# A change to a kernel

A Trainium2 kernel in Tile. Each change is traced through the code before it is run; then its result is given, and at the end why.

## The inputs

From the reference program:

~~~python
D_MODEL = 2048
BATCH = 1
SEQ = 256
DEPTH = 1
GRID_W = 64
WIN_H = 8
WIN_W = 16
Q_BLOCK = 128
HEAD_DIM = 128
NA_WIDTH = D_MODEL // 2
NA_HEADS = NA_WIDTH // HEAD_DIM
SSM_WIDTH = D_MODEL // 4
SSM_CH = 16
SSM_GROUPS = SSM_WIDTH // SSM_CH
SSM_STATE = 64
MEM_WIDTH = D_MODEL // 4
MEM_HEADS = 4
MEM_HEAD_DIM = MEM_WIDTH // MEM_HEADS
N_MEM = 256
MIX_WIDTH = NA_WIDTH + SSM_WIDTH + MEM_WIDTH
IN_WIDTH = 3 * NA_WIDTH + SSM_WIDTH + MEM_WIDTH
D_FF = 4 * D_MODEL
EPS = 1e-6
DT_MIN = 1e-3
DT_MAX = 1e-1
LAM_RE_MAX = -1e-4
kernel_name = "hybrid_natten_s5_memory_block"
_first_inputs = setup_inputs
_narrow_inputs = setup_inputs
~~~

The reference program's inputs, by name, type and shape:

~~~text
x: float32 [1, 256, 2048]
mem: float32 [1, 256, 2048]
norm_mix_pre: float32 [1, 2048]
w_in: float32 [1, 2048, 4096]
na_rpb: float32 [1, 8, 15, 31]
ssm_lam_re: float32 [1, 2, 32, 64]
ssm_lam_im: float32 [1, 2, 32, 64]
ssm_log_dt: float32 [1, 2, 32]
ssm_b_re: float32 [1, 2, 32, 64, 16]
ssm_b_im: float32 [1, 2, 32, 64, 16]
ssm_c_re: float32 [1, 2, 32, 16, 64]
ssm_c_im: float32 [1, 2, 32, 16, 64]
ssm_d: float32 [1, 32, 16]
w_glu: float32 [1, 512, 512]
b_glu: float32 [1, 512]
mem_norm: float32 [1, 2048]
w_mem_kv: float32 [1, 2048, 1024]
out_norm_na: float32 [1, 1024]
out_norm_ssm: float32 [1, 512]
out_norm_mem: float32 [1, 512]
w_out: float32 [1, 2048, 2048]
norm_mix_post: float32 [1, 2048]
norm_mlp_pre: float32 [1, 2048]
w_ff1: float32 [1, 2048, 8192]
w_ff2: float32 [1, 8192, 2048]
norm_mlp_post: float32 [1, 2048]
~~~

## The kernel

This version passes the check below. Parts that the changes do not touch are left out, as marked.

~~~python
import math
from contextlib import ExitStack
import numpy as np
import concourse.bass as bass
import concourse.tile as tile
from concourse import mybir
from concourse._compat import with_exitstack
from concourse.masks import make_identity
F32 = mybir.dt.float32
F32R = mybir.dt.float32r
I32 = mybir.dt.int32
AF = mybir.ActivationFunctionType
# ... lines 13 to 16 left out
D = 2048
KT = D // 128
# ... lines 19 to 23 left out
MEMH = 4
EPS = 1e-6
LAM_RE_MAX = -1e-4
SCALE = 128 ** -0.5
MASKED = -3.0e38
# ... lines 29 to 35 stand in the diff
    def k_outer(m, cols, rows=KT):
        for k in range(rows):
            p.extend((m, k, c) for c in cols)
    def out_outer(m, cols, ks):
# ... lines 40 to 46 stand in the diff
            out_outer("w_in", (h, 8 + h), range(KT))
    out_outer("w_out", range(16), range(12, 16))
    for o in range(0, 16, 2):
        if o == 2 * GLU_AT:
            out_outer("w_glu", range(4), range(4))
        out_outer("w_out", (o, o + 1), range(8))
    out_outer("w_out", range(16), range(8, 12))
    for h in range(2):
        b = HALF * h
        if h == 0:
            k_outer("w_ff1", range(b, b + G1))
            out_outer("w_ff1", range(b + G1, b + HALF), range(KT))
        else:
            out_outer("w_ff1", range(b, b + HALF), range(KT))
        for o in range(4):
            for k in range(b, b + HALF):
                p.extend(("w_ff2", k, c) for c in range(4 * o, 4 * o + 4))
# ... lines 64 to 73 left out
def hybrid_kernel(ctx: ExitStack, tc: tile.TileContext, A: dict, out: bass.AP, dbg=None):
    nc = tc.nc
    ctx.enter_context(tc.manual_schedule())
    mult, add, sub = ALU.mult, ALU.add, ALU.subtract
    V, G, ACT, PE = nc.vector, nc.gpsimd, nc.scalar, nc.tensor
    const = ctx.enter_context(tc.tile_pool(name="const", bufs=1))
    wpool = ctx.enter_context(tc.tile_pool(name="wpool", bufs=3))
    small = ctx.enter_context(tc.tile_pool(name="small", bufs=4))
    ps = ctx.enter_context(tc.tile_pool(name="ps", bufs=1, space=PSUM))
    def acc():
        return ps.tile([128, 512], F32, name="acc", tag="acc", bufs=4)
    def att():
        return ps.tile([128, 512], F32, name="att", tag="att", bufs=2)
    def big():
        return ps.tile([128, 1024], F32, name="big", tag="big", bufs=1)
    def tt(eng, o, a, b, op):
        eng.tensor_tensor(o, a, b, op=op)
    def stt(o, a, s, b, op0, op1):
        V.scalar_tensor_tensor(o, a, s, b, op0=op0, op1=op1)
    def ts(o, a, s1, op0, s2=None, op1=None, eng=None):
        if op1 is None:
            (eng or V).tensor_scalar(o, a, s1, None, op0=op0)
        else:
            (eng or V).tensor_scalar(o, a, s1, s2, op0=op0, op1=op1)
    def act(o, i, f=AF.Copy, **kw):
        ACT.activation(o, i, f, **kw)
    def split(h, l, src, g):
        act(h, src, AF.Copy, scale=g)
        stt(l, src, g, h.bitcast(F32), mult, sub)
    vecs = const.tile([128, NV], F32, name="vecs")
    ACT.dma_start(vecs, A["vecs"])
    lam = const.tile([128, 3, 32], F32, name="lam")
    ACT.dma_start(lam, A["lam"])
    ident = const.tile([128, 128], F32, name="ident")
# ... lines 108 to 142 stand in the diff
        cur, pos = -1, CH
        nd = nv = 0
    def w_dma(upto):
        while W.nd <= min(upto, NCHUNK - 1):
            c = W.nd
            for f in before_dma.pop(c, ()):
                f()
            W.raw[c] = wpool.tile([128, CH * 128], F32, name="wraw", tag="wraw", bufs=3)
            nc.sync.dma_start(W.raw[c], wsrc[c])
            W.nd += 1
    def w_conv(upto):
        while W.nv <= min(upto, NCHUNK - 1):
            c = W.nv
            w_dma(c)
            for f in before_conv.pop(c, ()):
                f()
            h = wpool.tile([128, CH * 128], F32R, name="wh", tag="wh", bufs=3)
            l = wpool.tile([128, CH * 128], F32R, name="wl", tag="wl", bufs=3)
# ... lines 161 to 169 stand in the diff
    def take(n):
        if W.pos == CH:
            if W.cur >= 0:
                del W.con[W.cur]
            W.cur += 1
# ... lines 175 to 181 stand in the diff
        return h[:, a:b], l[:, a:b]
    def mm3(o, wh, wl, xh, xl, start, stop):
        PE.matmul(o, wh, xh, start=start, stop=False, skip_group_check=True)
        PE.matmul(o, wh, xl, start=False, stop=False, skip_group_check=True)
        PE.matmul(o, wl, xh, start=False, stop=stop, skip_group_check=True)
    def mm_tok(o, fh, fl, wh, wl, start, stop):
        PE.matmul(o, fh, wh, start=start, stop=False, skip_group_check=True)
        PE.matmul(o, fh, wl, start=False, stop=False, skip_group_check=True)
        PE.matmul(o, fl, wh, start=False, stop=stop, skip_group_check=True)
    def rms(srcs, inv, name, bank=att, bcast=True):
        p = bank()
        for t in range(2):
            for i, s in enumerate(srcs):
                PE.matmul(p[:, t:t + 1], s[:, t * 128:(t + 1) * 128], ones[:, 0:1], start=(i == 0),
                          stop=(i == len(srcs) - 1), skip_group_check=True)
# ... lines 197 to 211 stand in the diff
            try:
# ... lines 213 to 226 stand in the diff
    a2 = A2.enter_context(tc.tile_pool(name="a2", bufs=1, side="right"))
    xH = a1.tile([128, KT, 256], F32R, name="xH", tag="x16", bufs=2)
    xL = a1.tile([128, KT, 256], F32R, name="xL", tag="x16", bufs=2)
    xst, mst = {}, {}
    sums = {}
    def stage_in(store, src, k0, k1):
        q = k0 // 4
        if q not in store:
            store[q] = a1.tile([128, 4, 256], F32, name="xst", tag="xst", bufs=2)
# ... lines 236 to 242 stand in the diff
        act(q, src, AF.Square, **kw)
        tt(G, sums[name], sums[name], q, add)
    def x_prep(k):
        src = xst[k // 4][:, k % 4, :]
        split(xH[:, k, :], xL[:, k, :], src, col(V_PRE, k))
        sumsq("x", src)
    memS = {}
    def m_prep(k):
        src = mst[k // 4][:, k % 4, :]
        m = a1.tile([128, 2, 256], F32R, name="memS", tag="asb", bufs=4)
        memS[k] = m
        split(m[:, 0, :], m[:, 1, :], src, col(V_MEM, k))
        sumsq("m", src)
    for k0, k1 in ((0, 1), (1, 2), (2, 4), (4, 8), (8, 12), (12, 16)):
        before_dma.setdefault(k0, []).append(lambda k0=k0, k1=k1: stage_in(xst, A["xT"], k0, k1))
    for k0 in range(0, 16, 4):
        before_dma.setdefault(14 + k0, []).append(lambda k0=k0: stage_in(mst, A["memT"], k0, k0 + 4))
    for k in range(KT):
        before_conv.setdefault(k, []).append(lambda k=k: x_prep(k))
        before_conv.setdefault(16 + k, []).append(lambda k=k: m_prep(k))
    n32 = [0]
    def t32(name):
        return const.tile([128, 32], F32, name=name)
    lr, th, r2, lbr, lbi, cfr, cfi = (t32(n) for n in ("lr", "th", "r2", "lbr", "lbi", "cfr", "cfi"))
    pw = const.tile([128, 7, 2, 32], F32, name="pw")
    def s32(name):
        return small.tile([128, 32], F32, name=name, tag=name, bufs=1)
    def exp32(o, x):
        t, n, r, p = s32("et"), s32("en"), s32("er"), s32("ep")
        ni = small.tile([128, 32], I32, name="eni", tag="eni", bufs=1)
        ts(t, x, -87.0, ALU.max, 88.0, ALU.min)
        ts(n, t, 1.4426950408889634, mult, 12582912.0, add)
        ts(n, n, -12582912.0, add)
        stt(r, n, -0.693359375, t, mult, add)
        stt(r, n, 2.12194440054690583e-4, r, mult, add)
        ts(p, r, 1.0 / 5040, mult)
        for c in (1.0 / 720, 1.0 / 120, 1.0 / 24, 1.0 / 6, 0.5, 1.0):
            stt(p, p, c, r, add, mult)
        ts(n, n, 127.0, add, 8388608.0, mult)
        V.tensor_copy(ni, n)
        stt(o, p, 1.0, ni.bitcast(F32), add, mult)
    def lam_task():
# ... lines 285 to 326 stand in the diff
        pc, psn = c, s
        for l in range(7):
            a, b = pw[:, l, 0, :], pw[:, l, 1, :]
            tt(V, t, psn, psn, mult)
# ... lines 331 to 338 stand in the diff
        tt(V, t, li, li, mult)
        tt(V, den, den, t, add)
        V.reciprocal(den, den)
        ts(r, lbr, -1.0, add)
        tt(V, a, r, lr, mult)
        tt(V, b, lbi, li, mult)
        tt(V, a, a, b, add)
        tt(V, cfr, a, den, mult)
        tt(V, a, lbi, lr, mult)
# ... lines 348 to 354 stand in the diff
    def load_b(ut):
        bpad[ut] = a2.tile([128, 2, 2, 4, 32], F32, name="bpad", tag="bpad", bufs=1)
        nc.sync.dma_start(bpad[ut], A["b"][:, ut])
    def load_c(ut):
# ... lines 359 to 364 stand in the diff
        load_b(ut)
        w = W1[ut] = a2.tile([128, 2, 2, 4, 64], F32, name="W1", tag="W1", bufs=1)
        b = bpad[ut]
        for d in range(2):
            ob = w[:, d, :, :, 32:64] if d == 0 else w[:, d, :, :, 0:32]
            ol = w[:, d, :, :, 0:32] if d == 0 else w[:, d, :, :, 32:64]
            t = a2.tile([128, 2, 4, 32], F32, name="pt", tag="pt", bufs=1)
            for (o, s, r_, i_) in ((ob, b[:, d], cfr, cfi), (ol, ob, lbr, lbi)):
                tt(V, t, s, bc4(i_, d, ut)[:, None].to_broadcast([128, 2, 4, 32]), mult)
# ... lines 374 to 380 stand in the diff
            for c in range(2):
                for h in range(2):
# ... lines 383 to 389 stand in the diff
        cc = CC[ut] = a2.tile([128, 2, 2, 2, 4, 32], F32, name="CC", tag="CC", bufs=1)
        for d in range(2):
            C, L = cc[:, d, 0], cc[:, d, 1]
            G.tensor_copy(C[:, 0], c[:, d, 0])
            ts(C[:, 1], c[:, d, 1], -1.0, mult, 0.0, add, eng=G)
            t = a2.tile([128, 2, 4, 32], F32, name="pt2", tag="pt2", bufs=1)
            tt(G, t, C, bc4(lbi, d, ut)[:, None].to_broadcast([128, 2, 4, 32]), mult)
# ... lines 397 to 403 stand in the diff
        p = att()
        w, cc = W1[ut], CC[ut]
        for d in range(2):
            for q in range(4):
                b = (32, 64) if d == 0 else (0, 32)
                for c in range(2):
                    PE.matmul(p[32 * q:32 * q + 32, d * 32:d * 32 + 32], w[:, d, c, q, b[0]:b[1]],
                              cc[:, d, 0, c, q, :], start=(c == 0), stop=(c == 1), skip_group_check=True,
                              tile_position=(0, 32 * q))
        for q in range(4):
            r = slice(32 * q, 32 * q + 32)
            act(BD[r, :, r], p[r, 0:64].rearrange("p (a b) -> p a b", a=2))
        stt(BD, ident[:, None, :].to_broadcast([128, 2, 128]), col(V_D, ut), BD, mult, add)
    def table(ut, d):
        T = TAB[ut, d] = a2.tile([128, 2, 4, 128], F32, name="tab", tag="tab", bufs=2)
        t = a2.tile([128, 2, 4, 64], F32, name="tabt", tag="tabt", bufs=1)
        G.memset(T[:, 0, :, 0:1], 1.0)
        G.memset(T[:, 1, :, 0:1], 0.0)
        for l in range(7):
            k = 1 << l
            def p(c):
                return pw[:, l, c, idx(ut, d)][:, None, :, None].to_broadcast([128, 2, 4, k])
            E, O = T[:, :, :, 0:k], T[:, :, :, k:2 * k]
            tt(G, t[:, :, :, 0:k], E, p(1), mult)
# ... lines 428 to 436 stand in the diff
        X = big()
        X5 = X.rearrange("p (h c s m) -> p h c s m", h=2, c=2, s=2)
        for c in range(2):
            for q in range(4):
                h = 64 * (q % 2)
                PE.matmul(X5[:, q % 2, c, q // 2, :], W1T[ut][h:h + 64, d, c, q // 2, :], U2[h:h + 64, 2 * ut + q // 2, :],
                          start=True, stop=True, skip_group_check=True)
        T = TAB[ut, d]
        AB = a2.tile([128, 2, 2, 512], F32, name="AB", tag="AB", bufs=2)
        a, b = AB[:, 0], AB[:, 1]
        a4 = a.rearrange("p c (q m) -> p c q m", q=4)
        b4 = b.rearrange("p c (q m) -> p c q m", q=4)
        for c in range(2):
            Xc = X5[:, :, c].rearrange("p h s m -> p s h m")
            tt(V, a4[:, c].rearrange("p (s h) m -> p s h m", s=2), Xc,
# ... lines 452 to 461 stand in the diff
                z = a[:, c, q * 128:(q + 1) * 128]
                if d:
# ... lines 464 to 483 stand in the diff
                      stop=False, skip_group_check=True)
        for i in range(2):
            for d in range(2):
                lam_c = (d == 0) == (i == 0)
# ... lines 488 to 491 left out
                                  CC[ut][:, d, 1 if lam_c else 0, c, q, :], HH[ut, d][:, c, q, h0:h0 + n],
                                  start=False, stop=(d == 1 and c == 1), skip_group_check=True,
                                  tile_position=(0, 32 * q))
        y = a2.tile([128, 256], F32, name="gy", tag="gy", bufs=1)
# ... lines 496 to 529 stand in the diff
        yHL["L"] = a2.tile([128, 4, 256], F32R, name="yL", tag="AB", bufs=2)
        half = const.tile([128, 1], F32, name="half")
# ... lines 532 to 540 stand in the diff
                      skip_group_check=True)
        P = a1.tile([128, 2, 256], F32, name="P", tag="asb", bufs=4)
        Pf = P.rearrange("p a b -> p (a b)")
        if bias is None:
            ts(Pf, p, -SCALE, mult)
        else:
            stt(Pf, p, -SCALE, bias.rearrange("p a b -> p (a b)"), mult, sub)
        mn = small.tile([128, 2], F32, name="mn", tag="mn")
        sm = small.tile([128, 2], F32, name="sm", tag="sm")
        V.tensor_reduce(mn, P, axis=AX.X, op=ALU.min)
        for t in range(2):
            act(P[:, t, :], P[:, t, :], AF.Exp, bias=mn[:, t:t + 1], scale=-1.0, accum_out=sm[:, t:t + 1])
# ... lines 553 to 559 stand in the diff
                PE.transpose(p[:, kt * 256 + t * 128:kt * 256 + (t + 1) * 128], P[:, t, kt * 128:(kt + 1) * 128],
# ... lines 561 to 567 stand in the diff
                      skip_group_check=True)
        if gcol is None:
            act(hl, p[:, 0:256])
# ... lines 571 to 582 stand in the diff
    def g0out(o):
# ... lines 584 to 601 stand in the diff
                s = uT[32 * q:32 * q + 32, :, i * 128:(i + 1) * 128]
                if i:
                    act(o, s)
# ... lines 605 to 635 stand in the diff
    memt = []
    def mem_task():
        rt, rb = st_rx["mt"], st_rx["mb"]
# ... lines 639 to 656 stand in the diff
        biasT[h] = a1.tile([128, 2, 256], F32, name="bias", tag="xst", bufs=2)
        nc.sync.dma_start(biasT[h], A["bias"][h])
    for g in range(2):
        pv2 = [acc(), acc()]
        for k in range(KT):
            wh, wl = take(4)
            for t in range(2):
                s = slice(t * 128, (t + 1) * 128)
                mm_tok(pv2[t], xH[:, k, s], xL[:, k, s], wh, wl, start=(k == 0), stop=(k == KT - 1))
        vt = a1.tile([128, 2, 512], F32, name="v", tag="v", bufs=2)
        for t in range(2):
            act(vt[:, t, :], pv2[t], AF.Copy, scale=rsX[:, t:t + 1])
        for h in range(4 * g, 4 * g + 4):
            load_bias(h)
            pp = acc()
            for j in range(2):
                for k in range(KT):
# ... lines 674 to 698 stand in the diff
        pp = acc()
        for j in range(2):
            for k in range(4):
                wh, wl = take(1)
                mm3(pp[:, j * 256:(j + 1) * 256], wh, wl, mixm[:, 0, k, :], mixm[:, 1, k, :], start=(k == 0),
                    stop=(k == 3))
        tt(V, acc1[:, o:o + 2, :], pp.rearrange("p (a b) -> p a b", a=2),
           st_rx["mo"][:, None, :].to_broadcast([128, 2, 256]), mult)
    drain(nf)
    mixs = {}
    def glu():
# ... lines 710 to 716 left out
        def fin():
            hb = const.tile([128, 4], F32, name="hb")
            ts(hb, vecs[:, V_BGLU:V_BGLU + 4], 0.5, mult)
            g4 = const.tile([128, 4], F32, name="g4")
            ts(g4, vecs[:, V_SSM:V_SSM + 4], 0.25, mult)
            for o in range(4):
                t = a2.tile([128, 256], F32, name="gt", tag="gt", bufs=1)
                act(t, pz[o // 2][:, (o % 2) * 256:(o % 2) * 256 + 256], AF.Tanh, bias=hb[:, o:o + 1], scale=0.5)
# ... lines 725 to 742 stand in the diff
            drain(st)
            gl = glu()
        pp = acc()
        for j in range(2):
            for k in range(8):
                wh, wl = take(1)
                mm3(pp[:, j * 256:(j + 1) * 256], wh, wl, mixn[:, 0, k, :], mixn[:, 1, k, :], start=(k == 0),
                    stop=(k == 7))
        t = a1.tile([128, 2, 256], F32, name="wt", tag="asb", bufs=4)
# ... lines 752 to 757 stand in the diff
        pp = acc()
        for j in range(2):
            for k in range(4):
                wh, wl = take(1)
# ... lines 762 to 767 left out
        else:
            q = a1.tile([128, 2, 256], F32, name="sq2", tag="asb", bufs=4)
            act(q, a, AF.Square)
            if o < 14:
                tt(G, s2, s2, q, add)
            else:
                last.append(q)
        for j in range(2):
            if o < 14:
                act(acc1[:, o + j, :], acc1[:, o + j, :], AF.Copy, scale=col(V_POST, o + j))
# ... lines 778 to 780 left out
    x1 = bp.tile([128, KT, 256], F32, name="x1")
    for k in range(0, KT, 4):
        nc.sync.dma_start(x1[:, k:k + 4, :], A["xT"][:, k:k + 4, :])
    hH = bp.tile([128, KT, 256], F32R, name="hH")
    hL = bp.tile([128, KT, 256], F32R, name="hL")
    q = last[0]
    r1, b1 = run(rms([s2[:, 0, :], s2[:, 1, :], q[:, 0, :], q[:, 1, :]], 1.0 / D, "r1"))
    for j in (14, 15):
        act(acc1[:, j, :], acc1[:, j, :], AF.Copy, scale=col(V_POST, j))
# ... lines 790 to 798 left out
    pg = [acc() for _ in range(4)] + [att(), att()] + [big()]
    def g1out(o):
        return (pg[o // 2] if o < 12 else pg[6])[:, (o % 2) * 256:(o % 2) * 256 + 256]
    for k in range(KT):
        if 0 < k < KT - 2:
            h_prep(k + 2)
        for o in range(G1):
            wh, wl = take(1)
            mm3(g1out(o), wh, wl, hH[:, k, :], hL[:, k, :], start=(k == 0 and o % 2 == 0), stop=(k == KT - 1))
# ... lines 808 to 815 left out
    def load_g3(o):
        g3t[o] = cp.tile([128, 512], F32, name="g3", tag="g3", bufs=2)
        nc.sync.dma_start(g3t[o], A["g3"][:, o * 512:(o + 1) * 512].to_broadcast([128, 512]))
    fs = small.tile([128, 2, 4], F32, name="fs", bufs=1)
    def f_evac(src, o):
# ... lines 821 to 823 left out
        tt(V, f, r, r, mult)
        act(pair2(fH, o), r, AF.Square)
        tt(V, pair2(fL, o), f, pair2(fH, o).bitcast(F32), sub)
    def g1_evac():
# ... lines 828 to 834 stand in the diff
            if k == 0:
                act(s3, x1[:, 0, :], AF.Square)
            else:
                q = cp.tile([128, 256], F32, name="sq3", tag="sq3", bufs=1)
                act(q, x1[:, k, :], AF.Square)
                tt(G, s3, s3, q, add)
            if k % 2 == 1:
                p = att()
                for t in range(2):
                    for j in range(2):
# ... lines 845 to 861 stand in the diff
                    wh, wl = take(1)
                    mm3(pp[:, j * 256:(j + 1) * 256], wh, wl, hH[:, k, :], hL[:, k, :], start=(k == 0),
                        stop=(k == KT - 1))
            f_evac(pp, o)
        if half == 0:
            drain(xt)
        for o in range(4):
# ... lines 869 to 877 left out
            for t in range(2):
                if half == 0:
                    act(facc[:, t, c], po[t])
                else:
# ... lines 882 to 884 left out
                    if o < 3:
                        tt(G, facc[:, t, c], facc[:, t, c], g3t[o][:, :], mult)
# ... lines 887 to 889 left out
    rt = st_rx["r2"]
    r22, r24, v, r = (small.tile([128, 2], F32, name=n, bufs=1) for n in ("r22", "r24", "fv", "fr2"))
    tt(V, r22, rt, rt, mult)
    tt(V, r24, r22, r22, mult)
# ... lines 894 to 900 stand in the diff
        tt(V, facc[:, t, c], facc[:, t, c], g3t[o][:, :], mult)
    for t in range(2):
        for o in range(4):
            c = slice(o * 512, (o + 1) * 512)
            stt(facc[:, t, c], facc[:, t, c], r[:, t:t + 1], x1t[:, t, c], mult, add)
# ... lines 906 to 911 left out
def arrange(inputs):
    I = {k: np.asarray(v) for k, v in inputs.items()}
    f = lambda n: I[n][0]
    def fmajor(a):
        return np.ascontiguousarray(a.T.reshape(KT, 128, a.shape[0]).transpose(1, 0, 2))
    def cols(v):
        return v.reshape(-1, 128).T
    A = {}
    A["w"] = stream({n: f(n) for n in ("w_in", "w_mem_kv", "w_glu", "w_out", "w_ff1", "w_ff2")})
    A["xT"] = fmajor(I["x"][0][PERM])
    A["memT"] = fmajor(I["mem"][0])
    A["vecs"] = np.ascontiguousarray(np.concatenate(
        [cols(f(n)) for n in ("norm_mix_pre", "mem_norm", "out_norm_na", "out_norm_ssm", "out_norm_mem",
                              "norm_mix_post", "norm_mlp_pre", "b_glu")] + [cols(f("ssm_d").reshape(-1))], axis=1))
# ... lines 926 to 953 left out
def kernel(**inputs):
    import concourse.bacc as bacc
    from concourse.bass_utils import run_bass_kernel_spmd
# ... lines 957 to 966 left out
~~~

## The check

Each version is built for the chip and then run in the instruction-level simulator with its race detector on. The run must end, and the outputs must be finite and agree with the reference within bounds. A version can fail by a data race, a semaphore race, a deadlock, NaN or inf, wrong values, a read of memory that it has not written, or a refusal by the build. The simulator fills memory that was never written with NaN and refuses most reads of bytes that still belong to an earlier tile. Tile gives a tile its slot at its first write; tiles of one tag take their slots in the order in which the code first writes them, while other ready work may be reordered; a deadlock over slots is found when the kernel is built.

## Change 1, to the kernel above

~~~diff
--- before.py
+++ after.py
@@ -29,7 +29,7 @@
 CH = 8
 G1 = 14
 HALF = DFF // 2 // 128
-GLU_AT = 5
+GLU_AT = 4
 V_PRE, V_MEM, V_NA, V_SSM, V_MO, V_POST, V_MLP, V_BGLU, V_D, NV = 0, 16, 32, 40, 44, 48, 64, 80, 84, 88
 def plan():
     p = []
@@ -40,7 +40,10 @@
         for c in cols:
             p.extend((m, k, c) for k in ks)
     k_outer("w_in", list(range(24, 28)) + list(range(28, 32)))
-    k_outer("w_mem_kv", range(8))
+    k_outer("w_mem_kv", range(8), KT - 2)
+    for cols in (range(4), range(4, 8)):
+        for k in range(KT - 2, KT):
+            p.extend(("w_mem_kv", k, c) for c in cols)
     for g in range(2):
         k_outer("w_in", range(16 + 4 * g, 20 + 4 * g))
         for h in range(4 * g, 4 * g + 4):
@@ -108,35 +111,49 @@
     make_identity(nc, ident)
     ones = const.tile([128, 2], F32, name="ones")
     G.memset(ones, 1.0)
-    mhalf = const.tile([128, 2], F32, name="mhalf")
-    G.memset(mhalf, -0.5)
     def col(base, i=0):
         return vecs[:, base + i:base + i + 1]
     tasks = []
-    credit = [0.0]
-    TICK = 2650.0
-    def spawn(gen, first=False):
-        tasks.insert(0, gen) if first else tasks.append(gen)
+    room = [0.0, 0.0]
+    TICK, CAP = 2600.0, 5000.0
+    def dv(n, k=1):
+        return k * (100 + 1.04 * n)
+    def pl(n, k=1):
+        return k * (130 + 2.25 * n)
+    def spawn(gen, pri=1):
+        i = sum(1 for t in tasks if t[0] <= pri)
+        tasks.insert(i, (pri, gen))
         return gen
-    def step(g):
+    def live(gen):
+        return any(t[1] is gen for t in tasks)
+    def step(gen):
         try:
-            credit[0] -= next(g) or 0.0
+            c = next(gen) or ()
+            d, p, e = (tuple(c) + (0, 0, 0))[:3]
+            room[0] += e - d
+            room[1] += e - p
         except StopIteration:
-            tasks.remove(g)
-    def tick(conv):
-        credit[0] = min(credit[0] + TICK - conv, 4000.0)
-        for g in list(tasks):
-            if credit[0] <= 0:
+            tasks[:] = [t for t in tasks if t[1] is not gen]
+    def tick(d, p):
+        room[0] = min(room[0] + TICK - d, CAP)
+        room[1] = min(room[1] + TICK - p, CAP)
+        for _, g in list(tasks):
+            if room[0] <= 0 or room[1] <= 0:
                 break
             step(g)
     def drain(g):
-        while g in tasks:
-            step(g)
+        while live(g):
+            for _, t in list(tasks):
+                step(t)
+    def wait_for(g):
+        while live(g):
+            yield ()
     wsrc = A["w"]
     NCHUNK = wsrc.shape[0]
     AHEAD, PREF = 2, 3
     before_dma, before_conv = {}, {}
-    on_pool = set(range(24, 104, 4))
+    pool_share = [False]
+    on_pool = {}
     class W:
         raw = {}
         con = {}
@@ -161,9 +178,10 @@
             r = W.raw.pop(c)
             n = CH * 128
             cuts = [0, 256, n] if c == 0 else [0, n]
+            on_pool[c] = pool_share[0] and room[1] > 2300.0 and room[0] < 3000.0
             for a, b in zip(cuts, cuts[1:]):
                 act(h[:, a:b], r[:, a:b])
-                tt(G if c in on_pool else V, l[:, a:b], r[:, a:b], h[:, a:b].bitcast(F32), sub)
+                tt(G if on_pool[c] else V, l[:, a:b], r[:, a:b], h[:, a:b].bitcast(F32), sub)
             W.con[c] = (h, l)
             W.nv += 1
             w_dma(c + PREF)
@@ -175,7 +193,7 @@
             W.pos = 0
             w_conv(W.cur + AHEAD)
             if W.cur > 0:
-                tick(0.0 if W.cur + AHEAD in on_pool else 1262.0)
+                tick(0.0 if on_pool.get(W.cur + AHEAD) else 1200.0, 2400.0 if on_pool.get(W.cur + AHEAD) else 0.0)
         h, l = W.con[W.cur]
         a, b = W.pos * 128, (W.pos + n) * 128
         W.pos += n
@@ -197,15 +215,17 @@
         v = small.tile([128, 2], F32, name="rv", tag="rv")
         ts(v, p[:, 0:2], inv, mult, EPS, add)
         r = const.tile([128, 2], F32, name="rs_" + name)
-        newton(r, v)
-        yield 1000
+        rsqrt(r, v)
+        yield 2200, 0, 400
         if not bcast:
             return r, None
-        b = const.tile([128, 256], F32, name="rb_" + name, tag="rb", bufs=4)
+        yield ()
+        b = const.tile([128, 256], F32, name="rb_" + name, tag="rb", bufs=3)
         for t in range(2):
             PE.matmul(p[:, 256 + t * 128:256 + (t + 1) * 128], r[:, t:t + 1].to_broadcast([128, 128]), ident,
                       start=True, stop=True, skip_group_check=True)
         act(b, p[:, 256:512])
+        yield 0, 0, 400
         return r, b
     def run(g):
         while True:
@@ -213,14 +233,17 @@
                 next(g)
             except StopIteration as e:
                 return e.value
-    def newton(r, v):
+    def rsqrt(r, v):
+        h = small.tile([128, 2], I32, name="rh", tag="rh")
         y = small.tile([128, 2], F32, name="ry", tag="ry")
         t = small.tile([128, 2], F32, name="rt", tag="rt")
-        tt(G, y, v, mhalf, ALU.pow)
-        tt(V, t, y, y, mult)
-        tt(V, t, t, v, mult)
-        ts(t, t, -0.5, mult, 1.5, add)
-        tt(V, r, y, t, mult)
+        ts(h, v.bitcast(I32), 1, ALU.logical_shift_right)
+        ts(y.bitcast(I32), h, -1.0, mult, 1597463007.0, add)
+        for i in range(4):
+            tt(V, t, y, y, mult)
+            tt(V, t, t, v, mult)
+            ts(t, t, -0.5, mult, 1.5, add)
+            tt(V, r if i == 3 else y, y, t, mult)
     A1 = ExitStack()
     A2 = ExitStack()
     a1 = A1.enter_context(tc.tile_pool(name="a1", bufs=1, side="left"))
@@ -236,7 +259,7 @@
         nc.sync.dma_start(store[q][:, k0 - 4 * q:k1 - 4 * q, :], src[:, k0:k1, :])
     def sumsq(name, src, eng=None, **kw):
         if name not in sums:
-            sums[name] = a1.tile([128, 256], F32, name="sum_" + name, tag="sums", bufs=3)
+            sums[name] = a1.tile([128, 256], F32, name="sum_" + name, tag="sums", bufs=2)
             act(sums[name], src, AF.Square, **kw)
             return
         q = a1.tile([128, 256], F32, name="sq", tag="sq", bufs=2)
@@ -285,42 +308,47 @@
         LR, LI, LD = lam[:, 0, :], lam[:, 1, :], lam[:, 2, :]
         dt, mag = s32("dt"), s32("mag")
         exp32(dt, LD)
-        yield 3500
+        yield 2500,
         ts(lr, LR, LAM_RE_MAX, ALU.min)
         tt(V, mag, lr, dt, mult)
         exp32(mag, mag)
-        yield 3500
+        yield 2800,
         tt(V, th, LI, dt, mult)
         k, r, y, sn, cs = s32("k"), s32("r"), s32("y"), s32("sn"), s32("cs")
-        ts(k, th, 1.0 / (2 * math.pi), mult, 12582912.0, add)
+        ts(k, th, 2 / math.pi, mult, 12582912.0, add)
         ts(k, k, -12582912.0, add)
-        stt(r, k, -6.28125, th, mult, add)
-        stt(r, k, -1.93500518798828125e-3, r, mult, add)
-        stt(r, k, -(2 * math.pi - 6.28125 - 1.93500518798828125e-3), r, mult, add)
-        ts(r, r, 0.5, mult)
+        stt(r, k, -1.5703125, th, mult, add)
+        stt(r, k, -4.837512969970703125e-4, r, mult, add)
+        stt(r, k, -(math.pi / 2 - 1.5703125 - 4.837512969970703125e-4), r, mult, add)
         tt(V, y, r, r, mult)
-        sc = [(-1.0) ** i / math.factorial(2 * i + 1) for i in range(7)]
-        cc = [(-1.0) ** i / math.factorial(2 * i) for i in range(8)]
-        ts(sn, y, sc[6], mult)
+        sc = [(-1.0) ** i / math.factorial(2 * i + 1) for i in range(6)]
+        cc = [(-1.0) ** i / math.factorial(2 * i) for i in range(7)]
+        ts(sn, y, sc[5], mult)
+        for i in range(4, 0, -1):
+            stt(sn, sn, sc[i], y, add, mult)
+        tt(V, sn, sn, r, mult)
+        tt(V, sn, sn, r, add)
+        ts(cs, y, cc[6], mult)
         for i in range(5, 0, -1):
-            stt(sn, sn, sc[i], y, add, mult)
-        stt(sn, sn, 1.0, r, add, mult)
-        ts(cs, y, cc[7], mult)
-        for i in range(6, 0, -1):
             stt(cs, cs, cc[i], y, add, mult)
         ts(cs, cs, 1.0, add)
-        yield 5000
-        tt(V, cs, cs, sn, mult)
-        ts(cs, cs, 2.0, mult)
-        tt(V, sn, sn, sn, mult)
-        ts(sn, sn, -2.0, mult, 1.0, add)
-        c, s, t = sn, cs, y
-        tt(V, k, c, c, mult)
-        tt(V, t, s, s, mult)
-        tt(V, k, k, t, add)
-        ts(k, k, -0.5, mult, 1.5, add)
-        tt(V, c, c, k, mult)
-        tt(V, s, s, k, mult)
+        yield 3500,
+        q, c, s, t = s32("q"), s32("c"), s32("s"), s32("t")
+        ts(q, k, 0.25, mult, 12582912.0, add)
+        ts(q, q, -12582912.0, add)
+        stt(k, q, -4.0, k, mult, add)
+        tt(V, q, k, k, mult)
+        ts(y, q, 1.0, ALU.is_equal)
+        tt(V, k, k, y, mult)
+        ts(y, q, 0.0, ALU.is_equal)
+        ts(q, q, 4.0, ALU.is_equal)
+        tt(V, y, y, q, sub)
+        tt(V, c, cs, y, mult)
+        tt(V, t, sn, k, mult)
+        tt(V, c, c, t, sub)
+        tt(V, s, sn, y, mult)
+        tt(V, t, cs, k, mult)
+        tt(V, s, s, t, add)
         tt(V, lbr, mag, c, mult)
         tt(V, lbi, mag, s, mult)
         tt(V, r2, mag, mag, mult)
@@ -331,8 +359,17 @@
             tt(V, a, pc, pc, mult)
             tt(V, a, a, t, sub)
             stt(b, pc, 2.0, psn, mult, mult)
+            if l == 0:
+                tt(V, k, a, a, mult)
+                tt(V, t, b, b, mult)
+                tt(V, k, k, t, add)
+                ts(k, k, -0.5, mult, 1.5, add)
+                tt(V, a, a, k, mult)
+                tt(V, b, b, k, mult)
             pc, psn = a, b
-        yield 9000
+            if l in (0, 3):
+                yield 3000,
+        yield 1600,
         den, a, b = k, s32("ca"), s32("cb")
         li = LI
         tt(V, den, lr, lr, mult)
@@ -348,7 +385,7 @@
         tt(V, b, r, li, mult)
         tt(V, a, a, b, sub)
         tt(V, cfi, a, den, mult)
-        yield 3000
+        yield 2200,
     def idx(ut, d):
         return slice(ut * 8 + d * 4, ut * 8 + d * 4 + 4)
     bpad, cpad = {}, {}
@@ -359,6 +396,7 @@
         cpad[ut] = a2.tile([128, 2, 2, 4, 32], F32, name="cpad", tag="cpad", bufs=1)
         nc.sync.dma_start(cpad[ut], A["c"][:, ut])
     W1, W1T, CC, TAB, HH = {}, {}, {}, {}, {}
+    TABOK, units = set(), []
     def bc4(x, d, ut):
         return x[:, idx(ut, d)][:, :, None].to_broadcast([128, 4, 32])
     def prep_b(ut):
@@ -374,7 +412,8 @@
                 tt(V, o, s, bc4(r_, d, ut)[:, None].to_broadcast([128, 2, 4, 32]), mult)
                 tt(V, o[:, 0], o[:, 0], t[:, 1], sub)
                 tt(V, o[:, 1], o[:, 1], t[:, 0], add)
-                yield 1500
+                yield 2 * dv(256) + 2 * dv(128),
+        yield ()
         wt = W1T[ut] = a2.tile([128, 2, 2, 2, 128], F32, name="W1T", tag="W1T", bufs=2)
         for d in range(2):
             p = att()
@@ -383,7 +422,7 @@
                     PE.transpose(p[:, (2 * c + h) * 128:(2 * c + h + 1) * 128],
                                  w[:, d, c, 2 * h:2 * h + 2, :].rearrange("p a b -> p (a b)"), ident)
             act(wt[:, d].rearrange("p a b c -> p (a b c)"), p)
-        yield 0
+            yield 0, 0, 440
     def prep_c(ut):
         load_c(ut)
         c = cpad[ut]
@@ -397,7 +436,7 @@
             tt(G, L, C, bc4(lbr, d, ut)[:, None].to_broadcast([128, 2, 4, 32]), mult)
             tt(G, L[:, 0], L[:, 0], t[:, 1], add)
             tt(G, L[:, 1], L[:, 1], t[:, 0], sub)
-            yield 0
+            yield 0, 1000 + 2 * pl(256) + 2 * pl(128)
     BD = const.tile([128, 2, 128], F32, name="BD")
     G.memset(BD, 0.0)
     def k0(ut):
@@ -428,9 +467,10 @@
             tt(G, O, E, p(0), mult)
             tt(G, O[:, 0], O[:, 0], t[:, 1, :, 0:k], sub)
             tt(G, O[:, 1], O[:, 1], t[:, 0, :, 0:k], add)
-            if l in (4, 5):
-                yield 0
-        yield 0
+            if l in (3, 4, 5):
+                yield 0, {3: 2800, 4: 1200, 5: 2200}[l]
+        yield 0, 4100
+        TABOK.add((ut, d))
     uT = a2.tile([128, 4, 256], F32, name="uT")
     U2 = a2.tile([128, 8, 128], F32, name="U2")
     def unit(ut, d):
@@ -452,10 +492,10 @@
                T[:, 0].rearrange("p (s h) m -> p s h m", s=2), mult)
             tt(V, b4[:, c].rearrange("p (s h) m -> p s h m", s=2), Xc,
                T[:, 1].rearrange("p (s h) m -> p s h m", s=2), mult)
-        yield 2500
+        yield dv(512, 4), 0, 1750
         tt(V, a[:, 0], a[:, 0], b[:, 1], add if d == 0 else sub)
         tt(V, a[:, 1], a[:, 1], b[:, 0], sub if d == 0 else add)
-        yield 1450
+        yield dv(512, 2),
         for q in range(4):
             i = ut * 8 + d * 4 + q
             for c in range(2):
@@ -464,20 +504,19 @@
                     z = z[:, ::-1]
                 V.tensor_tensor_scan(z, r2[:, i:i + 1].to_broadcast([128, 128]), z, 0.0, op0=mult, op1=add)
             if q == 1:
-                yield 1300
-        yield 1300
+                yield dv(130, 4),
+        yield dv(130, 4),
         Hd = HH[ut, d] = a2.tile([128, 2, 4, 128], F32, name="H", tag="H", bufs=2)
         tt(V, Hd, a4, T[:, 0][:, None].to_broadcast([128, 2, 4, 128]), mult)
         tt(G, b4, a4, T[:, 1][:, None].to_broadcast([128, 2, 4, 128]), mult)
-        yield 1262
+        units.append(1)
+        yield dv(1024), pl(1024)
         tt(G, Hd[:, 0], Hd[:, 0], b4[:, 1], sub if d == 0 else add)
         tt(G, Hd[:, 1], Hd[:, 1], b4[:, 0], add if d == 0 else sub)
-        yield 0
+        yield 0, pl(512, 2)
     yg = a2.tile([128, 4, 256], F32, name="yg")
     yHL = {}
     def ssm_out(ut):
-        k0(ut)
-        yield 800
         p = att()
         for i in range(2):
             PE.matmul(p[:, i * 128:(i + 1) * 128], BD[:, i, :], uT[:, ut, i * 128:(i + 1) * 128], start=(i == 0),
@@ -496,34 +535,39 @@
         t = a2.tile([128, 256], F32, name="gt", tag="gt", bufs=1)
         act(y, p[:, 0:256])
         act(t, p[:, 0:256], AF.Square)
-        yield 0
+        yield 0, 0, 2500
         ts(t, t, 0.044715, mult, 1.0, add, eng=G)
         tt(G, t, t, y, mult)
         act(t, t, AF.Tanh, scale=math.sqrt(2.0 / math.pi))
-        yield 0
+        yield 0, pl(256, 2)
         stt(yg[:, ut, :], t, 1.0, y, add, mult)
         if dbg:
             dbg(f"y{ut}", y)
-        yield 550
+        yield dv(256),
     ssm_done = []
+    def tab_task():
+        for n in range(8):
+            while n - len(units) >= 2:
+                yield ()
+            yield from table(n // 2, n % 2)
     def ssm_task():
         yield from prep_b(0)
-        yield from table(0, 0)
         while not ssm_done:
-            yield 0
+            yield ()
         for ut in range(4):
             yield from prep_c(ut)
             for d in range(2):
-                n = ut * 2 + d + 1
-                tb = table(n // 2, n % 2) if n < 8 else iter(())
-                for c in unit(ut, d):
-                    next(tb, None)
-                    yield c
-                for _ in tb:
-                    yield 0
+                while (ut, d) not in TABOK:
+                    yield ()
+                yield from unit(ut, d)
+                if d == 0:
+                    k0(ut)
+                    yield 500, 0, 600
+            nx = prep_b(ut + 1) if ut < 3 else iter(((), ()))
+            for c in (next(nx), next(nx)):
+                yield c
             yield from ssm_out(ut)
-            if ut + 1 < 4:
-                yield from prep_b(ut + 1)
+            yield from nx
         yield from ssm_fin()
     def ssm_fin():
         yHL["H"] = a2.tile([128, 4, 256], F32R, name="yH", tag="AB", bufs=2)
@@ -532,9 +576,10 @@
         V.memset(half, 0.5)
         for ut in range(4):
             split(yHL["H"][:, ut, :], yHL["L"][:, ut, :], yg[:, ut, :], half)
-            yield 550
+            yield dv(256),
     def att_task(qk, vt, bias, hl, name, gcol):
         q, k = qk[:, 0, :], qk[:, 1, :]
+        yield ()
         p = att()
         for t in range(2):
             PE.matmul(p[:, t * 256:(t + 1) * 256], q[:, t * 128:(t + 1) * 128], k, start=True, stop=True,
@@ -553,7 +598,8 @@
         V.reciprocal(sm, sm)
         for t in range(2):
             ts(P[:, t, :], P[:, t, :], sm[:, t:t + 1], mult)
-        yield 2400
+        yield 2 * dv(512) + 700, 0, 860
+        yield ()
         p = att()
         for kt in range(2):
             for t in range(2):
@@ -561,7 +607,7 @@
                              ident)
         PT = a1.tile([128, 2, 256], F32, name="PT", tag="asb", bufs=4)
         act(PT.rearrange("p a b -> p (a b)"), p)
-        yield 0
+        yield 0, 0, 440
         p = att()
         for kt in range(2):
             PE.matmul(p[:, 0:256], vt[:, kt, :], PT[:, kt, :], start=(kt == 0), stop=(kt == 1),
@@ -571,12 +617,15 @@
         else:
             split(hl[0], hl[1], p[:, 0:256], gcol)
         sumsq(name, p[:, 0:256])
-        yield 550 if gcol is not None else 0
-    lt = spawn(lam_task())
-    st = spawn(ssm_task())
+        yield dv(256) if gcol is not None else 0, pl(256), 860
+    def first():
+        yield from lam_task()
+        spawn(tab_task(), 8)
+        yield from ssm_task()
+    st = spawn(first(), 9)
     st_rx = {}
     def rx_task():
-        yield 0
+        yield ()
         st_rx["t"], st_rx["b"] = yield from rms([sums["x"]], 1.0 / D, "x", acc)
     pu = big()
     pq = [att(), att()]
@@ -584,18 +633,19 @@
         return pu[:, o * 256:(o + 1) * 256] if o < 4 else pq[(o - 4) // 2][:, (o % 2) * 256:(o % 2) * 256 + 256]
     for k in range(KT):
         if k == 14:
-            rx = spawn(rx_task(), first=True)
+            rx = spawn(rx_task(), pri=1)
         for o in range(8):
             wh, wl = take(1)
             mm3(g0out(o), wh, wl, xH[:, k, :], xL[:, k, :], start=(k == 0 and o % 2 == 0), stop=(k == KT - 1))
-    qkm = [a1.tile([128, 2, 256], F32, name=f"qkm{h}", tag="qk", bufs=4) for h in range(MEMH)]
+    qkm = a1.tile([128, MEMH, 2, 256], F32, name="qkm")
     drain(rx)
     def g0_evac():
         b = st_rx["b"]
         tt(V, uT, pu.rearrange("p (a b) -> p a b", a=4), b[:, None, :].to_broadcast([128, 4, 256]), mult)
-        for h in range(MEMH):
-            tt(V, qkm[h][:, 0, :], pq[h // 2][:, (h % 2) * 256:(h % 2) * 256 + 256], b, mult)
-        yield 3300
+        for j in range(2):
+            tt(V, qkm[:, 2 * j:2 * j + 2, 0, :], pq[j].rearrange("p (a b) -> p a b", a=2),
+               b[:, None, :].to_broadcast([128, 2, 256]), mult)
+        yield dv(1024) + dv(512, 2),
         for q in range(4):
             for i in range(2):
                 o = U2[64 * (q % 2) + 32 * i:64 * (q % 2) + 32 * i + 32, q // 2:8:2, :]
@@ -605,31 +655,41 @@
                 else:
                     V.tensor_copy(o, s)
             if q == 1:
-                yield 800
+                yield dv(300, 2),
         ssm_done.append(1)
         if dbg:
             dbg("uT", uT.rearrange("p a b -> p (a b)"))
-        yield 800
-    ge = spawn(g0_evac(), first=True)
+        yield dv(300, 2),
+    ge = spawn(g0_evac(), pri=1)
     def rm_task():
-        yield 0
+        yield ()
         st_rx["mt"], st_rx["mb"] = yield from rms([sums["m"]], 1.0 / D, "m")
     pk = [acc(), acc()]
     pv = [acc(), acc()]
-    for k in range(KT):
-        if k == 14:
-            rm = spawn(rm_task(), first=True)
+    def mem_k(k):
         for o in range(4):
             wh, wl = take(1)
             m = memS[k]
             mm3(pk[o // 2][:, (o % 2) * 256:(o % 2) * 256 + 256], wh, wl, m[:, 0, :], m[:, 1, :],
                 start=(k == 0 and o % 2 == 0), stop=(k == KT - 1))
+    def mem_v(k):
         wh, wl = take(4)
+        m = memS[k]
         for t in range(2):
             s = slice(t * 128, (t + 1) * 128)
             mm_tok(pv[t], m[:, 0, s], m[:, 1, s], wh, wl, start=(k == 0), stop=(k == KT - 1))
+    for k in range(KT):
+        if k == 14:
+            rm = spawn(rm_task(), pri=1)
+        if k < KT - 2:
+            mem_k(k)
+            mem_v(k)
+    for f in (mem_k, mem_v):
+        for k in range(KT - 2, KT):
+            f(k)
     drain(ge)
     drain(rm)
+    pool_share[0] = True
     mixm = a1.tile([128, 2, MEMH, 256], F32R, name="mixm")
     yna = a1.tile([128, NAH, 256], F32, name="yna")
     rsX, rbX = st_rx["t"], st_rx["b"]
@@ -639,18 +699,16 @@
         vm = a1.tile([128, 2, 512], F32, name="v", tag="v", bufs=2)
         for t in range(2):
             act(vm[:, t, :], pv[t], AF.Copy, scale=rt[:, t:t + 1])
-        yield 1000
         for j in range(2):
-            for h in (2 * j, 2 * j + 1):
-                tt(V, qkm[h][:, 1, :], pk[j][:, (h % 2) * 256:(h % 2) * 256 + 256], rb, mult)
-        yield 1900
+            tt(V, qkm[:, 2 * j:2 * j + 2, 1, :], pk[j].rearrange("p (a b) -> p a b", a=2),
+               rb[:, None, :].to_broadcast([128, 2, 256]), mult)
+        yield dv(512, 2),
         for h in range(MEMH):
-            yield from att_task(qkm[h], vm[:, :, h * 128:(h + 1) * 128], None, (mixm[:, 0, h, :], mixm[:, 1, h, :]),
+            yield from att_task(qkm[:, h], vm[:, :, h * 128:(h + 1) * 128], None, (mixm[:, 0, h, :], mixm[:, 1, h, :]),
                                 "mo", col(V_MO, h))
         r, b = yield from rms([sums["mo"]], 1.0 / 512, "mo")
         st_rx["mo"] = b
-        yield 800
-    mt = spawn(mem_task(), first=True)
+    mt = spawn(mem_task(), pri=1)
     naT = []
     biasT = {}
     def load_bias(h):
@@ -674,25 +732,22 @@
                     wh, wl = take(1)
                     mm3(pp[:, j * 256:(j + 1) * 256], wh, wl, xH[:, k, :], xL[:, k, :], start=(k == 0),
                         stop=(k == KT - 1))
-            qk = a1.tile([128, 2, 256], F32, name="qk", tag="qk", bufs=4)
+            qk = a1.tile([128, 2, 256], F32, name="qk", tag="qk", bufs=2)
             tt(V, qk, pp.rearrange("p (a b) -> p a b", a=2), rbX[:, None, :].to_broadcast([128, 2, 256]), mult)
             hh = h % 4
             naT.append(spawn(att_task(qk, vt[:, :, hh * 128:(hh + 1) * 128], biasT[h], yna[:, h, :], "na", None),
-                             first=True))
+                             pri=1))
     drain(mt)
     acc1 = a1.tile([128, 16, 256], F32, name="acc1", tag="x16", bufs=2)
     mixn = a1.tile([128, 2, NAH, 256], F32R, name="mixn", tag="x16", bufs=2)
     def na_fin():
-        for t in naT:
-            while t in tasks:
-                yield 0
         for h in range(NAH):
+            yield from wait_for(naT[h])
             split(mixn[:, 0, h, :], mixn[:, 1, h, :], yna[:, h, :], col(V_NA, h))
-            yield 550
+            yield dv(256),
         r, b = yield from rms([sums["na"]], 1.0 / 1024, "na")
         st_rx["na"] = b
-        yield 800
-    nf = spawn(na_fin(), first=True)
+    nf = spawn(na_fin(), pri=1)
     def pair2(ap, o):
         return ap[:, o:o + 2, :].rearrange("p a b -> p (a b)")
     for o in range(0, 16, 2):
@@ -725,18 +780,18 @@
                 stt(yg[:, o, :], t, 1.0, yg[:, o, :], add, mult)
                 sumsq("s", yg[:, o, :], scale=0.25)
                 if o % 2:
-                    yield 1100
+                    yield dv(256, 2), pl(256, 2)
+            yield ()
             r, b = yield from rms([sums["s"]], 1.0 / 512, "s")
-            yield 800
             mixs["H"] = a2.tile([128, 4, 256], F32R, name="mixsH", tag="AB", bufs=2)
             mixs["L"] = a2.tile([128, 4, 256], F32R, name="mixsL", tag="AB", bufs=2)
             for o in range(4):
                 tt(V, yg[:, o, :], yg[:, o, :], b, mult)
                 split(mixs["H"][:, o, :], mixs["L"][:, o, :], yg[:, o, :], g4[:, o:o + 1])
-                yield 1100
+                yield dv(256, 2),
             if dbg:
                 dbg("ys", yg.rearrange("p a b -> p (a b)"))
-        return spawn(fin(), first=True)
+        return spawn(fin(), pri=1)
     gl = None
     for o in range(0, 16, 2):
         if o == 2 * GLU_AT:
@@ -752,6 +807,7 @@
         tt(V, t, pp.rearrange("p (a b) -> p a b", a=2), st_rx["na"][:, None, :].to_broadcast([128, 2, 256]), mult)
         tt(G, acc1[:, o:o + 2, :], acc1[:, o:o + 2, :], t, add)
     drain(gl)
+    pool_share[0] = False
     last = []
     s2 = a1.tile([128, 2, 256], F32, name="s2")
     for o in range(0, 16, 2):
@@ -828,7 +884,7 @@
         for o in range(0, G1, 2):
             src = pg[o // 2][:, 0:512]
             f_evac(src, o)
-            yield 1500
+            yield dv(512, 2),
     s3 = cp.tile([128, 256], F32, name="s3")
     def x1_task():
         for k in range(KT):
@@ -845,17 +901,16 @@
                         PE.transpose(p[:, t * 256 + j * 128:t * 256 + (j + 1) * 128],
                                      x1[:, k - 1 + j, t * 128:(t + 1) * 128], ident)
                 act(x1t[:, :, (k - 1) * 128:(k + 1) * 128], p.rearrange("p (t n) -> p t n", t=2))
-                yield 300
+                yield 0, pl(256, 2), 440
         rt, _ = yield from rms([s3], 1.0 / D, "r2", bcast=False)
         st_rx["r2"] = rt
-        yield 800
-    ge = spawn(g1_evac())
+    ge = spawn(g1_evac(), 2)
     for half in range(2):
         o0 = G1 if half == 0 else 0
         for o in range(o0, HALF, 2):
             if half == 0 and o == o0 + 4:
                 drain(ge)
-                xt = spawn(x1_task())
+                xt = spawn(x1_task(), 3)
             pp = acc()
             for j in range(2):
                 for k in range(KT):
@@ -894,7 +949,7 @@
     V.tensor_reduce(v, fs, axis=AX.X, op=add)
     tt(V, v, v, r24, mult)
     ts(v, v, 1.0 / D, mult, EPS, add)
-    newton(r, v)
+    rsqrt(r, v)
     tt(V, r, r, r22, mult)
     o, c = 3, slice(3 * 512, 4 * 512)
     for t in range(2):
~~~

### Trace

1. Inventory, in diff order.
 - GLU_AT becomes 4. The `w_mem_kv` stream keeps its order for k<14, then sends cols 0-3 and cols 4-7 separately for k=14,15.
 - The credit becomes two rooms (Vector, Pool). `tick` steps tasks only while both are positive; `drain` steps every task.
 - `on_pool` is decided chunk by chunk, from the rooms, as the code is traced.
 - `rb` goes from 4 to 3 buffers and `sums` from 3 to 2. `newton` becomes the integer-seeded `rsqrt`.
 - `lam_task` changes its range reduction and adds tiles q, c, s, t.
 - `tab_task` splits off, and `k0` moves after unit d=0. `qkm` is one tile and `qk` has 2 buffers.
 - `mem_k`/`mem_v` are split, `mem_task` loses a yield, and the priorities change.

2. Does the weight order match its consumers? For k<14 the plan gives 8 columns; `mem_k` takes 1 four times and `mem_v` takes 4. Then chunk 30 holds cols 0-3 of k=14,15 and chunk 31 holds cols 4-7, which `for f in (mem_k, mem_v)` follows. GLU_AT is read by the plan and by the loop alike. They match.

3. Is the `rsqrt` sound? The seed is `h * -1 + 1597463007` in fp32, rounded by up to about 64 units of the bit pattern. Four Newton steps absorb that, and the last writes `r`. In `lam_task`, k reduces to -2..2; `y = (q==0)-(q==4)` is cos(k·pi/2) and `k*(q==1)` is sin(k·pi/2). `t` is its own tile, so `tt(V, t, psn, psn, mult)` destroys neither c nor s. The values hold.

4. Smaller tags. `rb`: na, s and r1 take the slots of x, m and mo; each last reader precedes the new write. `sums` in the order x, m, mo, na, s also finds its readers drained. Table n starts only when `n - len(units) < 2`, so unit n-2 has emitted its last T read. `W1` of ut+1 is written after `k0(ut)`. None of these collides.

5. Space, in bytes per partition, from printed tiles: wpool 36864, a1 92160, a2 71680, const about 8350, small about 3250. The sum is near 212300, against about 208 KiB. It fits narrowly on what is printed.

6. PSUM slots: `pq` holds both `att` banks until `g0_evac` step 1. Could `prep_b` transpose into `att` sooner? That depends on the rooms. Vector gains 1400 a tick. `first` steps at cur 1, 2, 4, 7, 9, 11, 12 (the seven lam yields) and at 14 (prep_b yield 1). At cur 15 rx leaves Vector at -598. `drain(rx)` makes three passes, so prep_b has made 4 yields, then `yield ()` comes before its `att()`. `ge` has priority 1, so its step 1 comes first. This one closes.

7. The `acc` tag has 4 buffers, and `pk = [acc(), acc()]`, `pv = [acc(), acc()]` take all four. They are released only by the first step of `mem_task` (`act(vm..., pv[t])` and the qkm products). `pv2 = [acc(), acc()]` is first written by the matmuls of chunk 32. Does that step come in time?

8. Order inside `take`: `w_conv(W.cur + AHEAD)` and then `tick`. At cur=32 it emits conversion 34, then ticks, then the pv2 matmul is emitted. If the tick steps nothing, cur=33 emits conversion 35 before its own tick. `wh` has 3 buffers, so 35 reuses chunk 32's slot. The cur=32 tick is therefore decisive.

9. Room arithmetic. After `drain(rx)`: Vector -3792 and Pool -400 (5400-2800, +400-1200, -2200).
 - Cur 16, 17: Vector is negative. Cur 18: ge step 1 costs 2430. Cur 20: ge step 2. Cur 21: ge step 3; tab 4100 leaves Pool 5000-4100=900; first takes `yield ()`.
 - Cur 22: Pool 3500-2800+440=1140. Cur 23: 3740-1200+440=2980.
 - Cur 24: 5000-2200-3248 (prep_c)=-448. Cur 25: 2152-4100=-1948. Cur 26: 652-3248=-2596; tab waits at n=2.
 - Cur 27: Pool 4, still positive; unit(0,0) step 1 adds 1750, giving 1754. Cur 28 to 30: unit steps 2, 3, 4; Pool is back at the 5000 cap; rm is spawned before 30.
 - Cur 31: rm's rms adds 400; the Hd step costs 2434 and appends to `units`. Pool 2966, Vector 2035.

10. `drain(ge)` is empty. `drain(rm)` needs three passes and steps tab and first too, with no room test.
 - Pass 1: table(1,0) 2800, then unit's last step 2564: Pool -2398.
 - Pass 2: +400 (rm), -1200 (tab), +600 (k0): -2598.
 - Pass 3: rm stops, -2200 (tab), +1750 (unit(0,1) step 1): -3048. Vector stays positive.

11. `mt` is then spawned and chunk 32 begins. Conversion 34 stays on Vector, since `room[1] > 2300.0` is false. The tick sets Pool to -3048+2600=-448, and `if room[0] <= 0 or room[1] <= 0: break` fires before any task. `mem_task` does not start.

12. Consequence. The first `mm_tok(pv2[0], ...)` waits for an `acc` slot. At cur=33 `act(h...)` of conversion 35 goes onto the Scalar queue, waiting for TensorE to finish chunk 32. Only then does the tick (Pool 2152) emit `act(vm...)`, behind that conversion; the qkm products lie behind its Vector `sub`, which reads h. The Trainium skill's PSUM page says the ScalarE and VectorE queues are strict FIFO and that TensorE's matmuls start in program order. So TensorE waits for pv or pk to be released, the release waits behind conversion 35, and that waits for TensorE. The code is under `tc.manual_schedule()`, so nothing printed moves `act(vm...)` ahead.

13. Remaining places. `vt` of g=1 needs the vm slot, which takes 21 mem steps in 32 ticks and looks reachable. `asb` and `bias` depend on similar pacing but are met later. The lines of `glu` that are left out do not bear on this.

14. Forecast: the cycle in step 12 is met first. It rests on deterministic generator arithmetic with a margin of 448 units, and on tasks being emitted in code order. It would show as a slot deadlock when the kernel is built. Values, space and tags otherwise look sound.

Verdict before the run: it deadlocks (chance of passing: 14 in 100).

### Result

The version deadlocked.

~~~text
DeadlockException: Deadlock detected!
Tile wh_1629 (needed by I-1631, InstActivation from kernel.py::102) is waiting for a slot of tag 'wh' (without tag= or offset=, a tile's tag is its name) of pool 'wpool' (bufs=3); all of that tag's slots are held by wh_1455, wh_1489, wh_1611.
Tile acc_1609 (needed by I-1617, InstMatmult from kernel.py::206) is waiting for a slot of tag 'acc' (without tag= or offset=, a tile's tag is its name) of pool 'ps' (bufs=4); all of that tag's slots are held by acc_930, acc_931, acc_932, acc_933.
Tile wraw_1633 (needed by I-1634, InstDMACopy from kernel.py::168) is waiting for a slot of tag 'wraw' (without tag= or offset=, a tile's tag is its name) of pool 'wpool' (bufs=3); all of that tag's slots are held by wraw_1459, wraw_1493, wraw_1615.
If the tiles on a line above must be live at the same time, raise bufs= for their tag or give some of them another tag.
  line 1017, in kernel: with tile.TileContext(nc) as tc:
~~~

## Trying a fix

Step 12 found this. `acc_930` to `acc_933` are `pk` and `pv`; `acc_1609` is the first `pv2` bank, wanted by I-1617. `wh_1629`, wanted by I-1631, and `wraw_1633` queue behind it. The removed `mhalf` credit's replacement, the two-room test, skips `mem_task`; its evacuation must be emitted unconditionally, before chunk 32.

~~~diff
--- before.py
+++ after.py
@@ -710,4 +710,5 @@
         st_rx["mo"] = b
     mt = spawn(mem_task(), pri=1)
+    step(mt)
     naT = []
     biasT = {}
~~~

`step(mt)` emits both `vm` copies and both `qkm` products before conversion 34 and the first `pv2` matmul, so all four `acc` banks are released by instructions ahead of the cycle. It needs only `st_rx["mt"]` and `st_rx["mb"]`, set by `drain(rm)`. It charges 1264 to Vector, which stays positive. The `v` slot for the second `vt` still depends on pacing, though about 20 steps in 31 ticks look reachable; later slots remain the risk. Chance of passing: 69 in 100.

The patched version passed the check.

The build now orders every instruction and the check passes; the patched version was not run on a chip. The patch cures the fault. It gives up only the room test for `mem_task`'s first step. "The removed `mhalf` credit's replacement" mixes two things: `mhalf` was the exponent operand of `newton`, and `credit` was the budget. The `v` slot that the second `vt` needs still depends on pacing; one pass does not guard it against retuned charges.

## Why change 1 failed

The deciding rule is in the message: a tag's slots are all held. The order comes from the code, where until `drain(mt)` only `tick` could start the evacuation.

In the older kernel the evacuation also stood in a task, but Pool work there yielded 0, so it could not drive `credit` down, and `drain` stepped only the task it was given.

On a chip. The build stops while the instructions are being ordered, so no program exists and nothing reaches a chip.

The trace in hindsight. The forecast was right. Steps 9 to 11 decided it: Pool room runs 2966, -2398, -2598, -3048, then -448, and all five recount correctly.

Step 9's "Vector -3792" is false: 1201.28 + 400 - 2200 - 3 × 1198.72 + 400 gives about -3795. Nothing turns on those 3 units, because Vector reaches 405 at chunk 18 all the same. Step 1's "loses a yield" undercounts: `mem_task` loses both `yield 1000` and `yield 800`, which changes nothing in the cycle.

Step 12's "nothing printed moves `act(vm...)` ahead" relied on a guess about `tc.manual_schedule()`; the result agrees with it. The failing build stopped short of settling the doubts in step 13 about `vt`, `asb` and `bias`. The patched version, which takes the first step of `mem_task` before the tick of chunk 32, passes, so none of them closes a cycle there.

To carry over. When a task scheduler gains a second budget that can stop it, work out that budget after each unconditional `drain`, and check that PSUM evacuations needed by the next tiles of the same tag are issued before the weight conversion that waits on those tiles' matmuls.
